# A change to a kernel

A Trainium2 kernel in raw Bass. Each change is traced through the code before it is run; then its result is given, and at the end why.

## The inputs

From the reference program:

~~~python
D_MODEL = 1024
BATCH = 1
SEQ = 256
DEPTH = 2
DEC_BATCH = 8
DEC_SEQ = 8
PAST_LEN = 2048
PAGE_SIZE = 128
D_MIX = 2 * D_MODEL
HG_WIDTH = D_MIX // 2
HG_KDIM = 128
HG_HEADS = HG_WIDTH // HG_KDIM
HG_VDIM = HG_WIDTH // HG_HEADS
HG_CHUNK = 32
LB_FLOOR = 1e-30
M_DINNER = D_MIX - HG_WIDTH
M_HEADDIM = 64
M_HEADS = M_DINNER // M_HEADDIM
M_DSTATE = 128
M_GROUPS = 2
CONV_W = 4
CONV_DIM = M_DINNER + 2 * M_GROUPS * M_DSTATE
M_CHUNK = 64
DT_MIN = 0.001
DT_MAX = 0.1
D_FF = 2816
EPS = 1e-6
PROJ_SIZES = (HG_HEADS * HG_KDIM, HG_HEADS * HG_KDIM, HG_HEADS * HG_VDIM, HG_HEADS * HG_VDIM, M_DINNER, CONV_DIM, M_HEADS)
D_PROJ = sum(PROJ_SIZES)
PROJ_SPLITS = tuple(int(s) for s in np.cumsum(PROJ_SIZES)[:-1])
kernel_name = "hymba_hgrn2_mamba2_macaron_step"
_drawn_inputs = setup_inputs
def setup_inputs(seed: int = 0) -> dict:
    key = jax.random.key(seed)
    ks = jax.random.split(key, 24)
    f32 = jnp.float32
    def nrm(k, shape, fan):
        return jax.random.normal(k, shape, f32) * (fan ** -0.5)
    def gauss(k, shape, s=1.0):
        return jax.random.normal(k, shape, f32) * s
    dt = jnp.exp(jax.random.uniform(ks[9], (DEPTH, M_HEADS), f32) * (math.log(DT_MAX) - math.log(DT_MIN)) + math.log(DT_MIN))
    return {
        "x_prompt": gauss(ks[0], (BATCH, SEQ, D_MODEL)),
        "x_sample": gauss(ks[1], (DEC_BATCH, DEC_SEQ, D_MODEL)),
        "state_hgrn": gauss(ks[2], (DEPTH, DEC_BATCH, HG_HEADS, HG_KDIM, HG_VDIM), 0.5),
        "state_ssm": gauss(ks[3], (DEPTH, DEC_BATCH, M_HEADS, M_HEADDIM, M_DSTATE), 0.5),
        "state_conv": gauss(ks[4], (DEPTH, DEC_BATCH, CONV_W - 1, CONV_DIM)),
        "w_in": nrm(ks[5], (DEPTH, D_MODEL, D_PROJ), D_MODEL),
        "hg_lb_logits": gauss(ks[6], (DEPTH, HG_HEADS * HG_KDIM)),
        "conv_w": nrm(ks[7], (DEPTH, CONV_W, CONV_DIM), CONV_W),
        "conv_b": gauss(ks[8], (DEPTH, CONV_DIM), 0.02),
        "dt_bias": dt + jnp.log(-jnp.expm1(-dt)),
        "a_log": jnp.log(jax.random.uniform(ks[10], (DEPTH, M_HEADS), f32, minval=1.0, maxval=16.0)),
        "d_skip": 1.0 + gauss(ks[11], (DEPTH, M_HEADS), 0.1),
        "hg_norm_w": 1.0 + gauss(ks[12], (DEPTH, HG_WIDTH), 0.05),
        "ssm_norm_w": 1.0 + gauss(ks[13], (DEPTH, M_DINNER), 0.05),
        "w_out": nrm(ks[14], (DEPTH, D_MIX, D_MODEL), D_MIX),
        "ffn1_w_gate": nrm(ks[15], (DEPTH, D_MODEL, D_FF), D_MODEL),
        "ffn1_w_up": nrm(ks[16], (DEPTH, D_MODEL, D_FF), D_MODEL),
        "ffn1_w_down": nrm(ks[17], (DEPTH, D_FF, D_MODEL), D_FF),
        "ffn2_w_gate": nrm(ks[18], (DEPTH, D_MODEL, D_FF), D_MODEL),
        "ffn2_w_up": nrm(ks[19], (DEPTH, D_MODEL, D_FF), D_MODEL),
        "ffn2_w_down": nrm(ks[20], (DEPTH, D_FF, D_MODEL), D_FF),
        "norm_gain": 1.0 + gauss(ks[21], (DEPTH, 6, D_MODEL), 0.05),
    }
def setup_inputs(seed=0):
    import zlib
    import numpy as np
    out = dict(_drawn_inputs(seed))
    spreads = {}
    factors = {}
    for name, (base, spread) in spreads.items():
        noise = np.random.default_rng([zlib.crc32(name.encode()), seed]).standard_normal(out[name].shape)
        drawn = base * np.exp(spread * noise) if base else spread * noise
        out[name] = __import__('jax').numpy.asarray(drawn.astype(out[name].dtype))
    for name, factor in factors.items():
        out[name] = (out[name] * factor).astype(out[name].dtype)
    return out
~~~

## The kernel

This version passes the check below. Parts that the changes do not touch are left out, as marked.

~~~python
from contextlib import ExitStack
import concourse.bass as bass
from concourse import mybir
F32 = mybir.dt.float32
F32R = mybir.dt.float32r
I32 = mybir.dt.int32
U8 = mybir.dt.uint8
ACT = mybir.ActivationFunctionType
ALU = mybir.AluOpType
ds = bass.ds
P = 128
LAYERS = 2
D = 1024
DT_ = D // P
SEQ = 256
NB, SL = 8, 8
NS = NB * SL
T = SEQ + NS
FF = 2816
FT = FF // P
KD = 128
HH_ = 8
HG = 4
MH, HD = 16, 64
PAIRS = MH // 2
CT = 12
# ... lines 27 to 55 left out
TILES = ((0, 128), (128, 128), (256, 64))
TURNS = (0, 2, 1)
# ... lines 58 to 63 left out
    def __init__(self, ctx, nc, name, per_layer, before=0):
        self.sem = ctx.enter_context(nc.semaphore(name))
        self.per_layer, self.before = per_layer, before
    def after(self, l, n):
        return l * self.per_layer + (n + self.before)
# ... lines 69 to 71 left out
def build(nc, a, o, ctx):
    base = (nc.sbuf_base + 31) // 32 * 32
    top = nc.sbuf_usable_end
    def place(name, shape, dtype, at):
        size = 4 if dtype in (F32, F32R, I32) else 1
        n = size
        for s in shape[1:]:
            n *= s
        assert at + n <= top, (name, at + n, top)
        return nc.alloc_sbuf_tensor_at(name, shape, dtype, offset=at), (at + n + 31) // 32 * 32
# ... lines 82 to 94 left out
    IDENT, at = place("IDENT", [P, P], F32, at)
# ... lines 96 to 121 left out
    XROW, e = place("XROW", [P, 3, D], F32, arena)
# ... lines 123 to 132 left out
    IBK, e = place("IBK", [NS, NB], I32, e)
    FB, e = place("FB", [NS, 2, NB], F32, e)
# ... lines 135 to 158 left out
    QM, _ = place("QM", [P, 2, HG, P], F32, e)
    VF0, e = place("VF0", [P, HG, T], F32, e)
# ... lines 161 to 167 stand in the diff
    VM, e = place("VM", [NS, NB // 2, KD], F32, e)
    YT, e = place("YT", [P, 2, KD], F32, e)
# ... lines 170 to 174 left out
    APC, e1 = place("APC", [P, 3, HG, 32], F32, e1)
# ... lines 176 to 186 left out
    XC, e = place("XC", [P, CT, T], F32, e)
    Z, _ = place("Z", [P, PAIRS, T], F32, at_hl + 8 * T * 4)
    at_dtx = e
    DTX, e = place("DTX", [P, 3, MH * HD], F32, e)
    BTOK, ebt = place("BTOK", [P, 3, 2 * P], F32, e)
# ... lines 192 to 196 left out
    SIN2, e6 = place("SIN2", [P, NB, KD], F32, at_acc)
    WXB, e6 = place("WXB", [P, MH * HD], F32, e6)
    assert e6 <= at_acc + 2 * 4 * XBW * 4
# ... lines 200 to 204 left out
    BMK, eco = place("BMK", [NS, NB // 2, P], F32, eco)
    assert eco <= at_hh + tail
    WX, e3 = place("WX", [P, 3, MH * HD], F32, at_xb)
# ... lines 208 to 214 stand in the diff
    YX, e4 = place("YX", [P, 2, 2, HD], F32, at_xh)
    SP, e4 = place("SP", [P, 2, P], F32, e4)
# ... lines 217 to 219 left out
    SQS, _ = place("SQS", [P, PAIRS, T], F32, at_xb)
    PS = ctx.enter_context(nc.psum_tensor("PS", [P, 8, 512], F32))
# ... lines 222 to 225 left out
    def sig(name, per_layer=0, before=0):
        return Signal(ctx, nc, name, per_layer, before)
    consts_done = sig("consts_done")
    iota_done = sig("iota_done")
# ... lines 230 to 236 stand in the diff
    lb_exp = sig("lb_exp")
    const_step = sig("const_step")
# ... lines 239 to 262 left out
    fk_ready = sig("fk_ready", 2 * 8)
    q_ready = sig("q_ready", 1 + 2)
# ... lines 265 to 277 stand in the diff
    ktok_ready = sig("ktok_ready", 2 * 3)
    sp1_ready = sig("sp1_ready", 2)
# ... lines 280 to 283 left out
    hs_in = tuple(sig(f"hs_in{s}", 2 * 16 * n) for s, n in enumerate(SLOT_HEADS))
    hs_stored = tuple(sig(f"hs_stored{s}", 2 * 16 * n, 16) for s, n in enumerate(SLOT_HEADS))
# ... lines 286 to 326 left out
    csturn_ready = sig("csturn_ready", 1)
    co_ready = sig("co_ready", 1)
    co_stored = sig("co_stored", 32)
    xturn_ready = sig("xturn_ready", 3)
# ... lines 331 to 336 stand in the diff
    ht1p_ready = sig("ht1p_ready", 1)
    ht1_ready = sig("ht1_ready", 1)
    span_ready = sig("span_ready", 2 * PAIRS)
    seg_ready = sig("seg_ready", PAIRS)
    e_ready = sig("e_ready", 4 * PAIRS)
    st_ready = sig("st_ready", 2 * PAIRS)
    ms_in = tuple(sig(f"ms_in{s}", 16 * n) for s, n in enumerate((3, 3, 2)))
    ms_stored = tuple(sig(f"ms_stored{s}", 16 * n, 16) for s, n in enumerate((3, 3, 2)))
# ... lines 345 to 351 stand in the diff
    ydone = sig("ydone", PAIRS)
    tri8p_step = sig("tri8p_step")
    supd_ready = sig("supd_ready", PAIRS)
    sdecayed = sig("sdecayed", PAIRS)
    spn_ready = sig("spn_ready", PAIRS)
    ssm_new = sig("ssm_new", PAIRS)
# ... lines 358 to 364 left out
    ysn_ready = sig("ysn_ready", PAIRS)
# ... lines 366 to 375 left out
    @block.sync
# ... lines 377 to 383 stand in the diff
            src = w[ds(l, 1), :, ds(c0, 256)].rearrange("o (k p) c -> p (o k) c", p=P)
            sp.dma_start(RAW[:, slot, :].rearrange("p (k c) -> p k c", c=256), src).then_inc(raw_landed[slot].sem, 16)
        def fetch_rows(l, w, u, r0):
            slot, n, _ = u
            sp.wait_ge(lo_ready.sem, lo_ready.after(l, n) + (1 - 2))
            src = w[ds(l, 1), ds(r0, 256), :].rearrange("o (k p) c -> p (o k) c", p=P)
            sp.dma_start(RAW[:, slot, :].rearrange("p (k c) -> p k c", c=D), src).then_inc(raw_landed[slot].sem, 16)
# ... lines 391 to 398 left out
        def ssm_state_in(l, i):
            sp.wait_ge(ms_stored[i % 3].sem, ms_stored[i % 3].after(l, i // 3 * 16))
            sp.dma_start(SIN[i % 3][:],
                         a["state_ssm"][ds(l, 1), :, 2 * i:2 * i + 2].rearrange("o b h p n -> (h p) (o b) n")
                         ).then_inc(ms_in[i % 3].sem, 16)
        def ssm_states_out(l, i):
            sp.wait_ge(spn_ready.sem, spn_ready.after(l, i + 1))
            sp.dma_start(o["ssm_prompt"][ds(l, 1), 0, 2 * i:2 * i + 2].rearrange("o h p n -> (o h p) n"),
                         SP[:, i % 2, :]).then_inc(sp_stored[i % 2].sem, 16)
            sp.wait_ge(ssm_new.sem, ssm_new.after(l, i + 1))
            sp.dma_start(o["ssm_sample"][ds(l, 1), :, 2 * i:2 * i + 2].rearrange("o b h p n -> (h p) (o b) n"),
                         SIN[i % 3][:]).then_inc(ms_stored[i % 3].sem, 16)
        for l in range(LAYERS):
# ... lines 412 to 420 left out
            for s in hs_stored:
                sp.wait_ge(s.sem, s.after(l, s.per_layer))
# ... lines 423 to 426 left out
            sp.wait_ge(xc_ready.sem, xc_ready.after(l, 2))
# ... lines 428 to 438 left out
        for c in range(4):
            d = slice(2 * P * c, 2 * P * c + 2 * P)
            sp.wait_ge(yout_ready.sem, 2 * c + 2)
            sp.dma_start(o["y_prompt"][0, :, d].rearrange("(n p) d -> p n d", p=P), YROW[:, 0:2, d]).then_inc(y_stored.sem, 16)
            sp.dma_start(o["y_sample"].rearrange("b t d -> (b t) d")[:, d], YROW[0:NS, 2, d]).then_inc(y_stored.sem, 16)
        sp.wait_ge(y_stored.sem, 128)
    @block.gpsimd
    def _(pool):
        nc.gpsimd.iota(IT[:], pattern=[[1, P]], base=0, channel_multiplier=0).then_inc(iota_done.sem, 1)
        nc.gpsimd.iota(IS[:], pattern=[[0, P]], base=0, channel_multiplier=1).then_inc(iota_done.sem, 1)
        nc.gpsimd.iota(IBK[:], pattern=[[-SL, NB]], base=0, channel_multiplier=1).then_inc(iota_done.sem, 1)
        nc.gpsimd.memset(WDT[:, :, MH:32], 0.0).then_inc(wdt_zero.sem, 1)
        pool.wait_ge(const_step.sem, 8)
        nc.gpsimd.tensor_tensor(DSEL[:], IDENT[:, 0:MH], IDENT[:, 32:32 + MH], ALU.add).then_inc(dsel_ready.sem, 1)
        for j in (2, 3):
            pool.wait_ge(dsel_ready.sem, j - 1)
            nc.gpsimd.tensor_tensor(DSEL[:], DSEL[:], IDENT[:, 32 * j:32 * j + MH], ALU.add).then_inc(dsel_ready.sem, 1)
        def blocked(src, n):
            return (src.rearrange("p (o v) -> p o v", o=1).broadcast_to([NS, NB // 2, n]),
                    BLK4[:].rearrange("p (b o) -> p b o", o=1).broadcast_to([NS, NB // 2, n]))
        def parted_queries(l, g):
# ... lines 460 to 462 left out
            for r in range(2):
                c = slice(SL * r, SL * r + SL)
                nc.gpsimd.tensor_copy(
                    QM[:, r].rearrange("p h (j c) -> p h j c", c=32)[:, :, :, c],
                    W[:, 0, :, SEQ:T].rearrange("p h (j c) -> p h j c", c=2 * SL)[:, :, :, c]).then_inc(qm_ready.sem, 1)
        def hgrn(l, g):
# ... lines 469 to 474 left out
            nc.gpsimd.tensor_tensor(SUF[:], one, one, ALU.mult).then_inc(hgz_ready.sem, 1)
# ... lines 476 to 481 stand in the diff
                    pool.wait_ge(upd_ready.sem, upd_ready.after(l, g * 4 + h))
                if g == 1 and h == 0:
                    pool.wait_ge(ohl_ready.sem, ohl_ready.after(l, 1))
                nc.gpsimd.tensor_tensor(VM[:], *blocked(VTOK[0:NS, 2, h * KD:(h + 1) * KD], KD),
# ... lines 486 to 492 left out
                nc.gpsimd.tensor_tensor(
                    s[:], s[:],
                    PROJ[g][0][:, h, SEQ + SL - 1:T:SL].rearrange("p (b o) -> p b o", o=1).broadcast_to([P, NB, KD]),
                    ALU.mult).then_inc(decayed.sem, 1)
        def blocked_keys(g):
            nc.gpsimd.tensor_tensor(
                BMK[:], BTOK[0:NS, 2, g * P:(g + 1) * P].rearrange("p (o v) -> p o v", o=1).broadcast_to([NS, NB // 2, P]),
                BLK4[:].rearrange("p (b o) -> p b o", o=1).broadcast_to([NS, NB // 2, P]), ALU.mult).then_inc(bmk_ready.sem, 1)
        def mamba(l):
            pool.wait_ge(xb_ready.sem, xb_ready.after(l, 12))
            pool.wait_ge(upd_ready.sem, upd_ready.after(l, 8))
            nc.gpsimd.tensor_tensor(CS[:, :, 0:3], XB[:, :, SEQ:PADP],
                                    ONES[:, 0:1].rearrange("p (a b) -> p a b", a=1).broadcast_to([P, CT, 3]),
                                    ALU.mult).then_inc(cs_ready.sem, 1)
            nc.gpsimd.tensor_copy(
                CS[:, :, 3:27].rearrange("p c (b j) -> p c b j", j=3),
                XB[:, :, PADP:].rearrange("p c (b j) -> p c b j", j=PADS)[:, :, :, SL:]).then_inc(cs_ready.sem, 1)
            pool.wait_ge(hs_stored[2].sem, hs_stored[2].after(l, 32))
            nc.gpsimd.memset(CM[:], 0.0).then_inc(cm_ready.sem, 1)
            pool.wait_ge(cm_ready.sem, cm_ready.after(l, 1))
            pool.wait_ge(rem_ready.sem, rem_ready.after(l, 3))
            pool.wait_ge(xc_ready.sem, xc_ready.after(l, 6))
            for r in range(2):
                c = slice(SL * r, SL * r + SL)
# ... lines 517 to 522 stand in the diff
                nc.gpsimd.tensor_tensor(
                    WX[0:tn, n, :].rearrange("p (h d) -> p h d", d=HD),
                    DTX[0:tn, n, :].rearrange("p (h d) -> p h d", d=HD),
                    REM[0:tn, n, :].rearrange("p (h o) -> p h o", o=1).broadcast_to([tn, MH, HD]),
                    ALU.mult).then_inc(wx_ready.sem, 1)
                if j == 0:
                    nc.gpsimd.tensor_tensor(
                        WXB[:].rearrange("p (h d) -> p h d", d=HD), DTX[:, 0, :].rearrange("p (h d) -> p h d", d=HD),
                        REM[:, 3, :].rearrange("p (h o) -> p h o", o=1).broadcast_to([P, MH, HD]), ALU.mult).then_inc(wx_ready.sem, 1)
# ... lines 532 to 534 left out
            for i in range(PAIRS):
# ... lines 536 to 562 left out
    def _(act):
        def copy(out, in_, scale=1.0):
            return nc.scalar.activation(out, in_, ACT.Copy, scale=scale)
        def split_hi(l, u):
# ... lines 567 to 569 left out
            copy(WH[:, slot, :], RAW[:, slot, :]).then_inc(hi_ready.sem, 1)
# ... lines 571 to 586 left out
        for s in (s2_stored, *hs_stored, *ms_stored, *sp_stored):
            copy(FREE[:], EPST[:]).then_inc(s.sem, 16)
            act.wait_ge(s.sem, 16)
        for n in (0, 2):
            t0, tn = TILES[n]
# ... lines 592 to 598 left out
        def inverse_root(l, n, to, ps):
# ... lines 600 to 602 left out
            nc.scalar.activation(RINV[:], RINV[:], ACT.Exp, scale=-0.5).then_inc(rinv_ready.sem, 1)
        def pre_norm(l, i):
            to, ready = (HH, ah_ready) if i == 1 else (XH, xh_ready)
            for n, k in enumerate(ENTRY):
                x_of(l, i, n)
                copy(to[:, k], X[:, k], gain(l, 2 * i, k)).then_inc(ready.sem, 1)
# ... lines 609 to 611 left out
            if l == 0 and i == 0:
                nc.scalar.activation(LBW[:, 3:5], LBW[:, 3:5], ACT.Exp).then_inc(lb_exp.sem, 1)
                nc.scalar.activation(PALL[:, :, C_A:C_A + MH], PALL[:, :, C_A:C_A + MH], ACT.Exp).then_inc(lb_exp.sem, 1)
            inverse_root(l, 2 * i + 1, RINV[:], PS[:, 7, 0:T])
            if i == 1:
                split_hi(l, ahead(unit(U_IN)))
                for c in range(4):
                    act.wait_ge(xn_ready.sem, xn_ready.after(l, 2 * c + 2))
                    copy(XH[:, 2 * c:2 * c + 2], XN[:, 2 * c:2 * c + 2]).then_inc(xh_ready.sem, 1)
# ... lines 621 to 629 left out
        def ffn(l, f, up, down):
            def pair(j, par, gate, up_):
# ... lines 632 to 637 left out
                copy(HH[:, ds(j * 2 - 22 * f, 2), :], HF[:, par]).then_inc(hh_ready.sem, 1)
# ... lines 639 to 647 left out
            copy(HH[:, 20:22, :], HF[:, 0]).then_inc(hh_ready.sem, 1)
# ... lines 649 to 662 left out
        def projected(l, g, c):
# ... lines 664 to 680 left out
            elif c < 4:
                if g == 0 and c == 2:
                    return
                copy(qf[:, h], ps, QSCALE).then_inc(q_ready.sem, 1)
            elif c < 6:
                copy(vf[:, h], ps).then_inc(v_ready.sem, 1)
# ... lines 687 to 690 left out
        def conv_input(l, j):
# ... lines 692 to 695 left out
            copy(XB[:, 2 * j:2 * j + 2, CW - 1:PADP], PS[:, 6:8, 0:SEQ]).then_inc(xb_ready.sem, 1)
            copy(XB[:, 2 * j:2 * j + 2, PADP:].rearrange("p c (b j) -> p c b j", j=PADS)[:, :, :, CW - 1:],
                 PS[:, 6:8, SEQ:T].rearrange("p c (b j) -> p c b j", j=SL)).then_inc(xb_ready.sem, 1)
            split_hi(l, ahead(u))
        def values(l, g):
            for j, n in enumerate(TURNS):
                tn = TILES[n][1]
                act.wait_ge(vturn_ready.sem, vturn_ready.after(l, g * 3 + j + 1))
                copy(VTOK[0:tn, n, :], PS[0:tn, 4 + j % 2, :]).then_inc(vtok_ready.sem, 1)
# ... lines 705 to 713 left out
        def conv_silu(l, q):
            act.wait_ge(tap_ready.sem, tap_ready.after(l, 12 * q + 12))
            nc.scalar.activation(XC[:, 4 * q:4 * q + 4, 0:SEQ], ACC[q][:, :, 0:SEQ], ACT.Silu).then_inc(xc_ready.sem, 1)
            nc.scalar.activation(
                XC[:, 4 * q:4 * q + 4, SEQ:].rearrange("p c (b j) -> p c b j", j=SL),
                ACC[q][:, :, PADP:].rearrange("p c (b j) -> p c b j", j=PADS)[:, :, :, 0:SL], ACT.Silu).then_inc(xc_ready.sem, 1)
# ... lines 720 to 724 left out
            split_hi(l, ahead(u))
        def tops(l, g):
# ... lines 727 to 744 stand in the diff
                    if half and j <= LAST_UNIT[g]:
                        projected(l, 1, j) if g == 0 else conv_input(l, j) if j < 6 else gate(l, 0)
# ... lines 747 to 756 left out
            if g == 1:
                act.wait_ge(cturn_ready.sem, cturn_ready.after(l, 1))
                for c in range(3):
                    copy(XB[:, c::3, PADP:].rearrange("p q (b j) -> p q b j", j=PADS)[:, :, :, 0:CW - 1],
                         PS[:, 5, c * 96:(c + 1) * 96].rearrange("p (b j q) -> p q b j", b=NB, q=4)).then_inc(pads_ready.sem, 1)
            for j, n in enumerate(TURNS):
                tn = TILES[n][1]
                act.wait_ge(kturn_ready.sem, kturn_ready.after(l, g * 3 + j + 1))
                copy(KTOK[0:tn, n, :], PS[0:tn, j, :]).then_inc(ktok_ready.sem, 1)
# ... lines 766 to 768 left out
            copy(S1[:], PS[:, 4, :].rearrange("p (h v) -> p h v", v=KD)).then_inc(s1_ready.sem, 1)
# ... lines 770 to 788 left out
            nc.scalar.activation(RTO[:], RTO[:], ACT.Exp, scale=-0.5).then_inc(orinv_ready.sem, 1)
# ... lines 790 to 797 left out
            copy(HH[:, 4 * g:4 * g + 4, :], SQO[:]).then_inc(ohh_ready.sem, 1)
# ... lines 799 to 801 left out
        def softplus(l):
            nc.scalar.preload_act_table_set("natural_log_exp_and_others")
            for f in range(2):
                for r, n in ROWS:
                    if f == 0:
                        act.wait_ge(dt_step.sem, dt_step.after(l, 4))
                        nc.scalar.activation(DTW[r, 2, n], DTW[r, 1, n], ACT.Exp).then_inc(dt_exp.sem, 1)
# ... lines 809 to 811 left out
        def mamba(l):
# ... lines 813 to 816 left out
            for k, (r, n) in enumerate(ROWS):
                nc.scalar.activation(REM[r, n], PS[r, 1, 0:48].rearrange("p (n h) -> p n h", h=MH)[:, n], ACT.Exp).then_inc(rem_ready.sem, 1)
            nc.scalar.activation(REM[:, 3], PS[:, 1, 48:64], ACT.Exp).then_inc(rem_ready.sem, 1)
            nc.scalar.activation(ECX[:], PS[:, 1, 80:144].rearrange("p (n c) -> p n c", c=32)[:, :, 0:MH], ACT.Exp).then_inc(ecx_ready.sem, 1)
            for r in (slice(0, MH), slice(32, 32 + MH)):
                copy(CUMT[r, :], PS[r, 0, 0:T]).then_inc(cum_ready.sem, 1)
            for r, n in ROWS:
                copy(CUMS[r, n], PS[r, 1, 64:112].rearrange("p (n h) -> p n h", h=MH)[:, n]).then_inc(cum_ready.sem, 1)
# ... lines 825 to 829 left out
            act.wait_ge(csturn_ready.sem, csturn_ready.after(l, 1))
            copy(CO[:].rearrange("p (b c) -> p b c", b=3), PS[0:27, 0:3, :]).then_inc(co_ready.sem, 1)
# ... lines 832 to 834 left out
            def decays(i):
                act.wait_ge(span_ready.sem, span_ready.after(l, 2 * i + 1))
# ... lines 837 to 843 stand in the diff
                for h in range(2):
                    r = slice(HD * h, HD * h + HD)
                    nc.scalar.activation(DEC[r, i % 2], PS[r, 4 + h, SEQ + SL - 1:T:SL], ACT.Exp).then_inc(e_ready.sem, 1)
            def tokens(j):
# ... lines 848 to 850 left out
                copy(BTOK[0:tn, n, :], PS[0:tn, 5 if j == 1 else 2, 0:2 * P]).then_inc(btok_ready.sem, 1)
# ... lines 852 to 860 left out
            copy(HT1[:].rearrange("p (g c) -> p g c", g=2), PS[:, 4:6, :]).then_inc(ht1_ready.sem, 1)
            nc.scalar.preload_act_table_set("exp_and_others")
            act.wait_ge(ecx_ready.sem, ecx_ready.after(l, 1))
            for i in range(PAIRS):
# ... lines 865 to 867 left out
                copy(HTS[:].rearrange("p (c b) n -> p c (b n)", c=2), PS[:, 6:8, :]).then_inc(hts_ready.sem, 1)
                act.wait_ge(yx_raw.sem, yx_raw.after(l, i + 1))
                if i:
                    act.wait_ge(y_ready.sem, y_ready.after(l, i))
                for s in range(2):
                    for h in range(2):
                        c = P * s + HD * h
                        copy(YX[:, s, h], PS[:, 1, c:c + HD], ECX[:, s, 2 * i + h:2 * i + h + 1]).then_inc(yx_ready.sem, 1)
                act.wait_ge(sp_stored[i % 2].sem, sp_stored[i % 2].after(l, i // 2 * 16))
                copy(SP[:, i % 2], PS[:, 1, 2 * P:3 * P]).then_inc(spn_ready.sem, 1)
                if i + 1 < PAIRS:
# ... lines 879 to 890 left out
            nc.scalar.activation(SQS[:, 0:2], SQS[:, 0:2], ACT.Exp, scale=-0.5).then_inc(srinv_ready.sem, 1)
            split_hi(l, unit(U_OUT + 2))
            act.wait_ge(co_stored.sem, co_stored.after(l, 32))
            for c in range(4):
# ... lines 895 to 897 left out
                copy(HH[:, 8 + 2 * c:10 + 2 * c, :], Z[:, 2 * c:2 * c + 2]).then_inc(yh_ready.sem, 1)
# ... lines 899 to 922 left out
        for c in range(4):
            d = slice(2 * P * c, 2 * P * c + 2 * P)
            act.wait_ge(yout_turned.sem, c + 1)
            copy(YROW[:, 0:2, d], PS[:, 2 * c, :].rearrange("p (n d) -> p n d", n=2)).then_inc(yout_ready.sem, 1)
            copy(YROW[0:NS, 2, d], PS[0:NS, 2 * c + 1, 0:2 * P]).then_inc(yout_ready.sem, 1)
    @block.vector
    def _(dve):
        V = nc.vector
# ... lines 931 to 951 left out
        V.tensor_scalar(IDENT[:], FIT[:], 0.0, None, ALU.is_equal).then_inc(const_step.sem, 1)
# ... lines 953 to 955 left out
        V.scalar_tensor_tensor(TRI8[:], FIX[0:NS, 0:NS], 8.0, TRI[0:NS, 0:NS], ALU.is_lt, ALU.mult).then_inc(const_step.sem, 1)
        V.scalar_tensor_tensor(USTR8[:], FIX[0:NS, 0:NS], 8.0, USTR[0:NS, 0:NS], ALU.is_lt, ALU.mult).then_inc(const_step.sem, 1)
# ... lines 958 to 960 left out
        V.tensor_copy(TRI8P[:].rearrange("p (j c) -> p j c", c=32)[:, :, 0:2 * SL],
                      TRI8[:].rearrange("p (j c) -> p j c", c=2 * SL)).then_inc(tri8p_step.sem, 1)
# ... lines 963 to 965 left out
        V.tensor_copy(MASK[:, 0], IDENT[:]).then_inc(const_step.sem, 1)
        V.tensor_tensor(MASK[:, 1:8], FGE[:, 0:7], FGE[:, 1:8], ALU.subtract).then_inc(const_step.sem, 1)
        V.tensor_scalar(FB[:, 0], IBK[:], 0.0, None, ALU.is_ge).then_inc(const_step.sem, 1)
        V.tensor_scalar(FB[:, 1], IBK[:], float(SL), None, ALU.is_ge).then_inc(const_step.sem, 1)
# ... lines 970 to 978 left out
        t0, tn = TILES[1]
# ... lines 980 to 990 left out
        for h in range(2):
            r = slice(HD * h, HD * h + HD)
            V.tensor_copy(PALL[r, :, C_DSK:C_DSK + PAIRS], pc[r, 2, :, h::2]).then_inc(params_done.sem, 1)
# ... lines 994 to 1099 left out
        def halves(buf, m):
# ... lines 1101 to 1103 left out
            v = buf[:, :, 0:SEQ].rearrange("p h (n two m) -> p h n two m", two=2, m=m)
# ... lines 1105 to 1107 left out
        def pick(l, g, i):
            b = 3 * (i % 2)
            q = V.copy_predicated(APC[:, 0:2].rearrange("p n h t -> p (n h) t"), MASKC[:, i:i + 1, :].broadcast_to([P, 2 * HG, 32]),
                                  PS[:, b, 0:2 * HG * 32].rearrange("p (h t) -> p h t", t=32))
            if i < 4:
                q = V.copy_predicated(APC[0:NS, 2], MASKC[0:NS, i:i + 1, :].broadcast_to([NS, HG, 32]),
                                      PS[0:NS, b, 2 * HG * 32:3 * HG * 32].rearrange("p (h t) -> p h t", t=32))
# ... lines 1115 to 1122 left out
        def older_tap(l, q, j):
            for c in range(4):
# ... lines 1125 to 1128 left out
                    dve.wait_ge(tap_ready.sem, tap_ready.after(l, 12 * q + 4 * (j - 1) + c + 1))
                acc = ACC[q][:, c, 0:CVW]
# ... lines 1131 to 1137 stand in the diff
                dve.wait_ge(q_first.sem, q_first.after(l, 1))
            w1, w2 = halves(W[:, 1], 1)
# ... lines 1140 to 1239 left out
        def spans(l, i):
            dve.wait_ge(seg_ready.sem, seg_ready.after(l, i + 1))
# ... lines 1242 to 1251 stand in the diff
        def mamba(l):
            for q in (1, 2):
# ... lines 1254 to 1257 left out
            for j, n in enumerate(TURNS):
# ... lines 1259 to 1261 left out
                V.tensor_tensor(DTX[0:tn, n, :].rearrange("p (h d) -> p h d", d=HD),
                                PS[0:tn, b:b + 2, :].rearrange("p b (h d) -> p (b h) d", d=HD),
                                DTT[0:tn, n, :].rearrange("p (h o) -> p h o", o=1).broadcast_to([tn, MH, HD]),
# ... lines 1265 to 1273 left out
            def weigh(i):
                g = i // 4
                dve.wait_ge(e_ready.sem, e_ready.after(l, 4 * i + 1))
# ... lines 1277 to 1283 stand in the diff
                if i + 1 < PAIRS:
                    spans(l, i + 1)
# ... lines 1286 to 1289 left out
                if i + 1 < PAIRS:
# ... lines 1291 to 1293 left out
                dve.wait_ge(y_ready.sem, y_ready.after(l, i + 1))
                V.scalar_tensor_tensor(XC[:, i], XC[:, i], col(C_DSK + i), PS[:, 0, 0:T], ALU.mult, ALU.add).then_inc(ydone.sem, 1)
            dve.wait_ge(z_ready.sem, z_ready.after(l, 4))
            dve.wait_ge(ydone.sem, ydone.after(l, PAIRS))
            for g in range(2):
                V.tensor_tensor(Z[:, 4 * g:4 * g + 4], XC[:, 4 * g:4 * g + 4], Z[:, 4 * g:4 * g + 4], ALU.mult).then_inc(yz_ready.sem, 1)
# ... lines 1300 to 1307 left out
            for k in range(PAIRS):
# ... lines 1309 to 1359 left out
    def _(pe):
        def hold_clock(bank, count):
            for _ in range(count):
                q = pe.matmul(PS[:, bank, T:T + P], IDENT[:], IDENT[:], start=True, stop=True)
# ... lines 1364 to 1366 left out
        for _ in range(2):
# ... lines 1368 to 1374 stand in the diff
            q.then_inc(x_turned.sem, 1)
        pe.wait_ge(params_in.sem, 16 * 9)
        for l in range(LAYERS):
            pe.transpose(PS[:, 6, l * NROW_A:(l + 1) * NROW_A], PROWA[:, l, :], IDENT[0:NROW_A, 0:NROW_A])
            pe.transpose(PS[:, 7, l * 48:(l + 1) * 48], PROWB[:, l, :], IDENT[0:48, 0:48])
# ... lines 1380 to 1490 left out
        def turn(src, n, bank, sem):
            t0, tn = TILES[n]
# ... lines 1493 to 1532 left out
        def hgrn(l, g):
# ... lines 1534 to 1566 left out
            if g == 1:
                for c in range(3):
                    q = pe.transpose(PS[:, 5, c * 96:(c + 1) * 96], CROW[:, c * P:(c + 1) * P], IDENT[0:96, 0:96])
# ... lines 1570 to 1581 stand in the diff
                    pe.wait_ge(pads_ready.sem, pads_ready.after(l, 3))
                for h in range(HG):
                    c = slice(h * KD, (h + 1) * KD)
                    q = pe.matmul(PS[:, 4 + n, c], KTOK[:, n, c], VTOK[:, n, c], start=True, stop=True)
                q.then_inc(s.sem, 1)
            pe.wait_ge(s1_ready.sem, s1_ready.after(l, g + 1))
            for h in range(HG):
                c = slice(h * KD, (h + 1) * KD)
                s = h % 3
                pe.wait_ge(hs_in[s].sem, hs_in[s].after(l, 16 * (g * SLOT_HEADS[s] + h // 3 + 1)))
# ... lines 1592 to 1598 stand in the diff
                    for j in range(4):
                        p = slice(32 * j, 32 * j + 32)
                        q = pe.matmul(PS[p, h, T:T + P], QM[:, r, h, p], HSIN[g][s][:, 2 * j + r], start=False, stop=(r == 1),
                                      skip_group_check=True)
# ... lines 1603 to 1614 left out
                pe.matmul(PS[:, h, SEQ:T].rearrange("p (j c) -> p j c", c=2 * SL), YT[:, h % 2],
                          IDENT[:].rearrange("p (j c) -> p j c", c=32)[:, :, 0:2 * SL], start=False, stop=True,
                          skip_group_check=True).then_inc(o_ready.sem, 1)
# ... lines 1618 to 1631 left out
        def mamba(l):
# ... lines 1633 to 1663 left out
            q.then_inc(csturn_ready.sem, 1)
# ... lines 1665 to 1667 left out
            def turned(j):
                t0, tn = TILES[TURNS[j]]
                b, bb = (3, 5) if j == 1 else (0, 2)
                for k in range(10):
                    c = (k % 4) * P
                    q = pe.transpose(PS[0:tn, (b + k // 4) if k < 8 else bb, c:c + P], XC[:, k, t0:t0 + tn], IDENT[:])
# ... lines 1674 to 1686 left out
            for j, n in enumerate(TURNS):
                t0, tn = TILES[n]
                b, c = ((6, 0), (6, 2 * P), (7, 0))[j]
                for g in range(2):
                    q = pe.matmul(PS[0:tn, b, c + g * P:c + g * P + tn], XC[:, 8 + g, t0:t0 + tn], XC[:, 10 + g, t0:t0 + tn],
# ... lines 1692 to 1694 left out
            pe.wait_ge(wx_ready.sem, wx_ready.after(l, 1))
            pe.wait_ge(dtx_ready.sem, dtx_ready.after(l, 2))
            pe.wait_ge(btok_ready.sem, btok_ready.after(l, 2))
            for g in range(2):
                q = pe.matmul(PS[:, 4 + g, :], BTOK[:, 0, g * P:(g + 1) * P], WX[:, 0, g * 512:(g + 1) * 512], start=True, stop=True)
            q.then_inc(ht1p_ready.sem, 1)
# ... lines 1701 to 1706 stand in the diff
                pe.wait_ge(ms_in[i % 3].sem, ms_in[i % 3].after(l, (i // 3 + 1) * 16))
                if i:
                    pe.wait_ge(hts_ready.sem, hts_ready.after(l, i))
# ... lines 1710 to 1715 stand in the diff
                for b in range(2):
# ... lines 1717 to 1730 stand in the diff
                if i == 0:
                    pe.wait_ge(cm_ready.sem, cm_ready.after(l, 3))
# ... lines 1733 to 1735 left out
                        q = pe.matmul(PS[p, 1, P:2 * P], CM[:, g, r, p], HTS[:, 2 * j + r], start=(r == 0), stop=(r == 1))
                q.then_inc(yx_raw.sem, 1)
# ... lines 1738 to 1756 stand in the diff
            by_rows(l, unit(U_OUT), 0, first=True)
            pe.wait_ge(sqssum_ready.sem, sqssum_ready.after(l, 4))
            for g in range(2):
                for b, t, n in SPARE:
                    q = pe.matmul(PS[:, b + 2 * g, T:T + n], ONES[:], SQS[:, 4 * g, t:t + n], start=False, stop=True,
                                  skip_group_check=True)
# ... lines 1763 to 1785 left out
        for c in range(4):
            pe.wait_ge(x_ready.sem, x_ready.after(LAYERS, 0) - 6 + 2 * c)
            for kk in range(2):
                for n, (t0, tn) in enumerate(TILES):
                    d = n * 2 * P + kk * P if n < 2 else kk * P
                    q = pe.transpose(PS[0:tn, 2 * c + n // 2, d:d + P], X[:, 2 * c + kk, t0:t0 + tn], IDENT[:])
            q.then_inc(yout_turned.sem, 1)
_INS = ("x_prompt", "x_sample", "state_hgrn", "state_ssm", "state_conv", "w_in", "hg_lb_logits", "conv_w", "conv_b",
# ... lines 1794 to 1809 left out
    return tuple(r.results[0][name] for name, _ in _OUTS)
~~~

## The check

Each version is built for the chip and then run in the instruction-level simulator with its race detector on. The run must end, and the outputs must be finite and agree with the reference within bounds. A version can fail by a data race, a semaphore race, a deadlock, NaN or inf, wrong values, a read of memory that it has not written, or a refusal by the build. The simulator fills memory that was never written with NaN and refuses most reads of bytes that still belong to an earlier tile.

## Change 1, to the kernel above

~~~diff
--- before.py
+++ after.py
@@ -161,7 +161,7 @@
     PROJ = ((PRE0, KF0, QF0, VF0, GO0), (PRE1, KF1, QF1, VF1, GO1))
     at_apr = e
     APR, e = place("APR", [P, 2, HG, P], F32, e)
-    ASM, e = place("ASM", [NS, HG, NS], F32, e)
+    ASM, e = place("ASM", [P, HG, NS], F32, e)
     VTOK, e = place("VTOK", [P, 3, HG * KD], F32, e)
     at_ktok = e
     KTOK, e = place("KTOK", [P, 3, HG * KD], F32, e)
@@ -208,7 +208,7 @@
     HT1, e3 = place("HT1", [P, MH * HD], F32, e3)
     assert e3 <= at_xb + CT * XBW * 4
     ST, _ = place("ST", [P, 2, 2, 2, P], F32, ebt)
-    STS, e7 = place("STS", [NS, 2, 2, NS], F32, e6)
+    STS, e7 = place("STS", [P, 2, 2, NS], F32, e6)
     DEC, e7 = place("DEC", [P, 2, NB], F32, e7)
     ECX, e7 = place("ECX", [P, 2, MH], F32, e7)
     assert e7 <= at_acc + 2 * 4 * XBW * 4
@@ -230,7 +230,7 @@
     params_in = sig("params_in")
     params_turned = sig("params_turned")
     params_done = sig("params_done")
-    x_rows_in = tuple(sig(f"x_rows_in{n}") for n in range(3))
+    x_rows_in = tuple(sig(f"x_rows_in{n}") for n in range(2))
     bank_free = sig("bank_free", 6)
     x_turned = sig("x_turned")
     lb_step = sig("lb_step")
@@ -265,13 +265,12 @@
     q_first = sig("q_first", 1)
     v_ready = sig("v_ready", 2 * 2)
     go_ready = sig("go_ready", 2 * 2)
-    hgz_ready = sig("hgz_ready", 2 * 4)
+    hgz_ready = sig("hgz_ready", 2 * 5)
     w_ready = sig("w_ready", 2 * 16)
     tree_ready = sig("tree_ready", 2 * 14)
     score_ready = sig("score_ready", 2 * 8)
     picked = sig("picked", 2 * TREE_END)
-    spread_ready = sig("spread_ready", 2 * 6)
-    tops_ready = sig("tops_ready", 2 * 3)
+    apr_ready = sig("apr_ready", 2 * 9)
     vturn_ready = sig("vturn_ready", 2 * 3)
     vtok_ready = sig("vtok_ready", 2 * 3)
     kturn_ready = sig("kturn_ready", 2 * 3)
@@ -331,6 +330,7 @@
     dtx_ready = sig("dtx_ready", 3)
     btok_ready = sig("btok_ready", 3)
     g_ready = sig("g_ready", 2)
+    st_used = sig("st_used", PAIRS)
     gm_ready = sig("gm_ready", 3)
     wx_ready = sig("wx_ready", 4)
     bmk_ready = sig("bmk_ready", 2)
@@ -345,7 +345,7 @@
     hts_turned = sig("hts_turned", PAIRS)
     hts_ready = sig("hts_ready", PAIRS)
     y_ready = sig("y_ready", PAIRS)
-    cm_ready = sig("cm_ready", 3)
+    cm_ready = sig("cm_ready", 5)
     ecx_ready = sig("ecx_ready", 1)
     yx_raw = sig("yx_raw", PAIRS)
     yx_ready = sig("yx_ready", 4 * PAIRS)
@@ -377,7 +377,7 @@
     def _(sp):
         for n in range(2):
             sp.dma_start(XROW[:, n, :], a["x_prompt"][0, n * P:(n + 1) * P, :]).then_inc(x_rows_in[n].sem, 16)
-        sp.dma_start(XROW[0:NS, 2, :], a["x_sample"].rearrange("b t d -> (b t) d")).then_inc(x_rows_in[2].sem, 16)
+        sp.dma_start(XROW[0:NS, 2, :], a["x_sample"].rearrange("b t d -> (b t) d")).then_inc(x_rows_in[1].sem, 16)
         def fetch_columns(l, w, u, c0):
             slot, n, _ = u
             sp.wait_ge(lo_ready.sem, lo_ready.after(l, n) + (1 - 2))
@@ -476,6 +476,9 @@
             nc.gpsimd.memset(APR[:], 0.0).then_inc(hgz_ready.sem, 1)
             nc.gpsimd.memset(ASM[:], 0.0).then_inc(hgz_ready.sem, 1)
             nc.gpsimd.memset(APC[:], 0.0).then_inc(hgz_ready.sem, 1)
+            pool.wait_ge(hgz_ready.sem, hgz_ready.after(l, g * 5 + 4))
+            nc.gpsimd.memset(VTOK[NS:P, 2, :], 0.0).then_inc(hgz_ready.sem, 1)
+            pool.wait_ge(hgz_ready.sem, hgz_ready.after(l, g * 5 + 5))
             for h in range(HG):
                 pool.wait_ge(vtok_ready.sem, vtok_ready.after(l, g * 3 + 2))
                 if h:
@@ -517,6 +520,12 @@
                 nc.gpsimd.tensor_copy(
                     CM[:, :, r].rearrange("p g (j c) -> p g j c", c=32)[:, :, :, c],
                     XC[:, 10:12, SEQ:T].rearrange("p g (j c) -> p g j c", c=2 * SL)[:, :, :, c]).then_inc(cm_ready.sem, 1)
+            pool.wait_ge(csturn_ready.sem, csturn_ready.after(l, 1))
+            pool.wait_ge(cm_ready.sem, cm_ready.after(l, 3))
+            nc.gpsimd.memset(DTX[NS:P, 2, :], 0.0).then_inc(cm_ready.sem, 1)
+            pool.wait_ge(cm_ready.sem, cm_ready.after(l, 4))
+            nc.gpsimd.memset(STS[NS:P], 0.0).then_inc(cm_ready.sem, 1)
+            pool.wait_ge(cm_ready.sem, cm_ready.after(l, 5))
             for j, n in enumerate(TURNS):
                 tn = TILES[n][1]
                 pool.wait_ge(dtx_ready.sem, dtx_ready.after(l, j + 1))
@@ -727,18 +736,18 @@
             act.wait_ge(picked.sem, picked.after(l, (g + 1) * TREE_END))
             for j in range(4):
                 p = slice(32 * j, 32 * j + 32)
-                copy(APR[p, :, :, p].rearrange("p n h t -> p (n h) t"), APC[p, 0:2].rearrange("p n h t -> p (n h) t")).then_inc(spread_ready.sem, 1)
+                copy(APR[p, :, :, p].rearrange("p n h t -> p (n h) t"), APC[p, 0:2].rearrange("p n h t -> p (n h) t")).then_inc(apr_ready.sem, 1)
             for j in range(2):
                 p = slice(32 * j, 32 * j + 32)
-                copy(ASM[p, :, p], APC[p, 2]).then_inc(spread_ready.sem, 1)
+                copy(ASM[p, :, p], APC[p, 2]).then_inc(apr_ready.sem, 1)
             act.wait_ge(score_ready.sem, score_ready.after(l, g * 8 + 7))
             for j in (0, 2):
                 p, c = slice(32 * j, 32 * j + 32), slice(32 * j + 32, 32 * j + 64)
                 copy(APR[p, :, :, c].rearrange("p n h t -> p (n h) t"),
-                     PS[p, 0, 0:2 * HG * 32].rearrange("p (h t) -> p h t", t=32)).then_inc(tops_ready.sem, 1)
+                     PS[p, 0, 0:2 * HG * 32].rearrange("p (h t) -> p h t", t=32)).then_inc(apr_ready.sem, 1)
             act.wait_ge(score_ready.sem, score_ready.after(l, g * 8 + 8))
             copy(APR[0:64, :, :, 64:P].rearrange("p n h t -> p (n h) t"),
-                 PS[0:64, 3, :].rearrange("p (h t) -> p h t", t=64)).then_inc(tops_ready.sem, 1)
+                 PS[0:64, 3, :].rearrange("p (h t) -> p h t", t=64)).then_inc(apr_ready.sem, 1)
         def hgrn(l, g):
             def beside(place):
                 for j, half in HALVES[place]:
@@ -837,7 +846,7 @@
                 nc.scalar.activation(ST[:, i % 2].rearrange("p n h t -> p (n h t)"), ST[:, i % 2].rearrange("p n h t -> p (n h t)"), ACT.Exp
                                      ).then_inc(e_ready.sem, 1)
                 act.wait_ge(span_ready.sem, span_ready.after(l, 2 * i + 2))
-                nc.scalar.activation(STS[:, i % 2].rearrange("p h t -> p (h t)"), STS[:, i % 2].rearrange("p h t -> p (h t)"), ACT.Exp
+                nc.scalar.activation(STS[0:NS, i % 2].rearrange("p h t -> p (h t)"), STS[0:NS, i % 2].rearrange("p h t -> p (h t)"), ACT.Exp
                                      ).then_inc(e_ready.sem, 1)
                 if i > 1:
                     act.wait_ge(sdecayed.sem, sdecayed.after(l, i - 1))
@@ -1131,7 +1140,7 @@
                 V.scalar_tensor_tensor(acc, XB[:, k, j:j + CVW], col(C_CW + CT * j + k), acc, ALU.mult, ALU.add).then_inc(tap_ready.sem, 1)
         def first_weighted(l, g):
             pre, kf, qf = PROJ[g][0:3]
-            dve.wait_ge(hgz_ready.sem, hgz_ready.after(l, g * 4 + 4))
+            dve.wait_ge(hgz_ready.sem, hgz_ready.after(l, g * 5 + 5))
             dve.wait_ge(fk_ready.sem, fk_ready.after(l, g * 8 + 8))
             dve.wait_ge(q_ready.sem, q_ready.after(l, 2 * g + 1))
             if g == 0:
@@ -1242,10 +1251,10 @@
             if i == 0:
                 dve.wait_ge(cum_ready.sem, cum_ready.after(l, 4))
             if i > 1:
-                dve.wait_ge(y_ready.sem, y_ready.after(l, i - 1))
+                dve.wait_ge(st_used.sem, st_used.after(l, i - 1))
             for n, (t0, tn) in enumerate(TILES):
                 for h in range(2):
-                    q = V.tensor_scalar(ST[:, i % 2, n, h] if n < 2 else STS[:, i % 2, h], PS[0:tn, 4 + h, t0:t0 + tn],
+                    q = V.tensor_scalar(ST[:, i % 2, n, h] if n < 2 else STS[0:NS, i % 2, h], PS[0:tn, 4 + h, t0:t0 + tn],
                                         CUMS[0:tn, n, 2 * i + h:2 * i + h + 1], 0.0, ALU.subtract, ALU.min)
                 if n:
                     q.then_inc(span_ready.sem, 1)
@@ -1277,7 +1286,7 @@
                 s = ST[:, i % 2]
                 V.tensor_tensor(s, s, GM[:, 0:2, g:g + 1, :].broadcast_to([P, 2, 2, P]), ALU.mult).then_inc(st_ready.sem, 1)
                 dve.wait_ge(e_ready.sem, e_ready.after(l, 4 * i + 2))
-                s = STS[:, i % 2]
+                s = STS[0:NS, i % 2]
                 V.tensor_tensor(s, s, GM[0:NS, 2, g:g + 1, 0:NS].broadcast_to([NS, 2, NS]), ALU.mult).then_inc(st_ready.sem, 1)
             weigh(0)
             for i in range(PAIRS):
@@ -1368,7 +1377,7 @@
             pe.matmul(PS[:, 5, 0:8], ONES[:], ONES[:, 0:8], start=True, stop=True).then_inc(unit_done.sem, 1)
         pe.wait_ge(consts_done.sem, 1)
         for n, (t0, tn) in enumerate(TILES):
-            pe.wait_ge(x_rows_in[n].sem, 16)
+            pe.wait_ge(x_rows_in[min(n, 1)].sem, 32 if n else 16)
             for k in range(DT_):
                 c = (k % 4) * P
                 q = pe.transpose(PS[:, 2 * n + k // 4, c:c + tn], XROW[0:tn, n, k * P:(k + 1) * P], IDENT[0:tn, 0:tn])
@@ -1570,12 +1579,11 @@
                 q.then_inc(cturn_ready.sem, 1)
             beside(7)
             pe.wait_ge(w_ready.sem, w_ready.after(l, g * 16 + 16))
-            pe.wait_ge(tops_ready.sem, tops_ready.after(l, g * 3 + 2))
+            pe.wait_ge(apr_ready.sem, apr_ready.after(l, g * 9 + 8))
             for j, n in enumerate(TURNS):
                 turn(W[:, 1], n, j, kturn_ready)
             beside(8)
-            pe.wait_ge(spread_ready.sem, spread_ready.after(l, g * 6 + 6))
-            pe.wait_ge(tops_ready.sem, tops_ready.after(l, g * 3 + 3))
+            pe.wait_ge(apr_ready.sem, apr_ready.after(l, g * 9 + 9))
             for n, s in enumerate((sp1_ready, sp2_ready)):
                 pe.wait_ge(ktok_ready.sem, ktok_ready.after(l, g * 3 + 2 * n + 1))
                 if g == 1:
@@ -1592,7 +1600,9 @@
                 pe.matmul(PS[:, h, 0:P], VTOK[:, 0, c], APR[:, 0, h], start=True, stop=True)
                 pe.matmul(PS[:, h, P:SEQ], VTOK[:, 1, c], APR[:, 1, h], start=False, stop=False, skip_group_check=True)
                 pe.matmul(PS[:, h, P:SEQ], S1[:, h], W[:, 0, h, P:SEQ], start=False, stop=True, skip_group_check=True)
-                pe.matmul(PS[:, h, SEQ:T], VTOK[0:NS, 2, c], ASM[:, h], start=False, stop=False, skip_group_check=True)
+                if h == 0:
+                    pe.wait_ge(hgz_ready.sem, hgz_ready.after(l, g * 5 + 5))
+                pe.matmul(PS[:, h, SEQ:T], VTOK[:, 2, c], ASM[:, h], start=False, stop=False, skip_group_check=True)
                 if h == 0:
                     pe.wait_ge(qm_ready.sem, qm_ready.after(l, 3 * g + 3))
                 for r in range(2):
@@ -1701,6 +1711,13 @@
             pe.wait_ge(gm_ready.sem, gm_ready.after(l, 3))
             pe.wait_ge(btok_ready.sem, btok_ready.after(l, 3))
             pe.wait_ge(dtx_ready.sem, dtx_ready.after(l, 3))
+            def weighted_back(i):
+                pe.wait_ge(yx_ready.sem, yx_ready.after(l, 4 * i + 4))
+                pe.matmul(PS[:, 0, P:SEQ], YX[:, 0].rearrange("p h d -> p (h d)"), IDENT[:], start=False, stop=True,
+                          skip_group_check=True)
+                pe.matmul(PS[:, 0, SEQ:T].rearrange("p (j c) -> p j c", c=2 * SL), YX[:, 1].rearrange("p h d -> p (h d)"),
+                          IDENT[:].rearrange("p (j c) -> p j c", c=32)[:, :, 0:2 * SL], start=False, stop=True,
+                          skip_group_check=True).then_inc(y_ready.sem, 1)
             for i in range(PAIRS):
                 g = i // 4
                 cc = slice(i * P, (i + 1) * P)
@@ -1710,6 +1727,15 @@
                 for b in range(NB):
                     q = pe.transpose(PS[:, 6 + b // 4, (b % 4) * P:(b % 4 + 1) * P], SIN[i % 3][:, b], IDENT[:])
                 q.then_inc(hts_turned.sem, 1)
+                if i:
+                    weighted_back(i - 1)
+                    pe.wait_ge(spn_ready.sem, spn_ready.after(l, i))
+                else:
+                    pe.wait_ge(ht1_ready.sem, ht1_ready.after(l, 1))
+                    pe.wait_ge(wx_ready.sem, wx_ready.after(l, 4))
+                pe.matmul(PS[:, 1, 2 * P:3 * P], WXB[:, cc], BTOK[:, 0, g * P:(g + 1) * P], start=True, stop=False)
+                pe.matmul(PS[:, 1, 2 * P:3 * P], WX[:, 1, cc], BTOK[:, 1, g * P:(g + 1) * P], start=False, stop=True)
+                pe.matmul(PS[:, 1, 0:P], XC[:, 10 + g, P:SEQ], HT1[:, cc], start=True, stop=True)
                 pe.wait_ge(bmk_ready.sem, bmk_ready.after(l, g + 1))
                 if i:
                     pe.wait_ge(ssm_new.sem, ssm_new.after(l, i))
@@ -1717,14 +1743,6 @@
                     r = slice(32 * b, 32 * b + 32)
                     q = pe.matmul(PS[:, 2 + b, :], WX[r, 2, cc], BMK[r].rearrange("p b n -> p (b n)"), start=True, stop=True)
                 q.then_inc(supd_ready.sem, 1)
-                if i:
-                    pe.wait_ge(spn_ready.sem, spn_ready.after(l, i))
-                else:
-                    pe.wait_ge(ht1_ready.sem, ht1_ready.after(l, 1))
-                    pe.wait_ge(wx_ready.sem, wx_ready.after(l, 4))
-                pe.matmul(PS[:, 1, 2 * P:3 * P], WXB[:, cc], BTOK[:, 0, g * P:(g + 1) * P], start=True, stop=False)
-                pe.matmul(PS[:, 1, 2 * P:3 * P], WX[:, 1, cc], BTOK[:, 1, g * P:(g + 1) * P], start=False, stop=True)
-                pe.matmul(PS[:, 1, 0:P], XC[:, 10 + g, P:SEQ], HT1[:, cc], start=True, stop=True)
                 if i + 1 < PAIRS:
                     running_sums(i + 1)
                 pe.wait_ge(hts_ready.sem, hts_ready.after(l, i + 1))
@@ -1738,19 +1756,16 @@
                 pe.wait_ge(st_ready.sem, st_ready.after(l, 2 * i + 2))
                 if i:
                     pe.wait_ge(ydone.sem, ydone.after(l, i))
+                else:
+                    pe.wait_ge(cm_ready.sem, cm_ready.after(l, 5))
                 for n, (t0, tn) in enumerate(TILES):
-                    for h in range(2):
-                        c = (2 * i + h) * HD
-                        pe.matmul(PS[HD * h:HD * h + HD, 0, t0:t0 + tn], DTX[0:tn, n, c:c + HD],
-                                  ST[:, i % 2, n, h] if n < 2 else STS[:, i % 2, h], start=(n == 0), stop=(n == 0),
-                                  skip_group_check=True)
-                pe.wait_ge(yx_ready.sem, yx_ready.after(l, 4 * i + 2))
-                pe.matmul(PS[:, 0, P:SEQ], YX[:, 0].rearrange("p h d -> p (h d)"), IDENT[:], start=False, stop=True,
-                          skip_group_check=True)
-                pe.wait_ge(yx_ready.sem, yx_ready.after(l, 4 * i + 4))
-                pe.matmul(PS[:, 0, SEQ:T].rearrange("p (j c) -> p j c", c=2 * SL), YX[:, 1].rearrange("p h d -> p (h d)"),
-                          IDENT[:].rearrange("p (j c) -> p j c", c=32)[:, :, 0:2 * SL], start=False, stop=True,
-                          skip_group_check=True).then_inc(y_ready.sem, 1)
+                    for j in range(4):
+                        c = 2 * i * HD + 32 * j
+                        q = pe.matmul(PS[32 * j:32 * j + 32, 0, t0:t0 + tn], DTX[:, n, c:c + 32],
+                                      ST[:, i % 2, n, j // 2] if n < 2 else STS[:, i % 2, j // 2], start=(n == 0), stop=(n == 0),
+                                      skip_group_check=True)
+                q.then_inc(st_used.sem, 1)
+            weighted_back(PAIRS - 1)
             pe.wait_ge(ohl_ready.sem, ohl_ready.after(l, 2))
             pe.wait_ge(ydone.sem, ydone.after(l, PAIRS))
             pe.wait_ge(spn_ready.sem, spn_ready.after(l, PAIRS))
~~~

### Trace

1. The hunks in order.
 - ASM and STS grow from NS to P partitions, with the same bytes per partition.
 - `x_rows_in` goes from three semaphores to two; the sample load joins `x_rows_in[1]`, and PE waits 16, 32, 32.
 - `hgz_ready` goes from 4 to 5 per group; `spread_ready` (6) and `tops_ready` (3) merge into `apr_ready` (9).
 - `st_used` is new, and `cm_ready` goes from 3 to 5.
 - Pool gains memsets of VTOK[64:128, 2], DTX[64:128, 2] and STS[64:128].
 - ACT and DVE slice STS to 0:NS. `spans` waits on `st_used` instead of `y_ready`.
 - In hgrn, PE contracts VTOK and ASM over 128 rows after an `hgz_ready` wait.
 - In mamba, PE defers the YX matmuls (`weighted_back`), moves the three bank 1 matmuls above `supd`, and splits the bank 0 products into four 32-column tiles.

2. Space. ASM is 4*64*4 = 1024 bytes per partition and STS is 2*2*64*4 = 1024, both before and after. `place` counts only `shape[1:]`, so no offset moves and no assert changes.

3. `x_rows_in`. Index 0 receives one DMA (16). Index 1 receives two (32), and PE waits 16 for n=0 and 32 for n=1 and n=2. Could 16 mixed increments from two DMAs satisfy a wait early? The danger the Trainium skill describes ("DMA: Bandwidth & Descriptors") is an intermediate value met by either DMA; 32 is the full total of both, so no partial mixture meets it. Closed.

4. `apr_ready`. ACT increments 4 (APR diagonal), 2 (ASM), 2 (tops from bank 0), then 1 (bank 3), which is 9. The wait `g * 9 + 8` comes before PE turns W into banks 0 to 2, and the two bank 0 reads are numbers 7 and 8. The wait `g * 9 + 9` covers the bank 3 read and all of APR and ASM. For l=1, g=1 the last value is 18+18 = 36. All increments come from one engine whose queue the Trainium skill calls strict FIFO, and the first six precede the tops in program order anyway. The stronger waits add no cycle: the ACT copies need `picked`, which DVE raises after PE's scores, and `score_ready`, which PE supplies before them.

5. `hgz_ready`. The printed Pool increments are SUF, APR, ASM and APC (4). Then `pool.wait_ge(hgz_ready.sem, ... g * 5 + 4)`, the VTOK memset (5), and a wait for 5. Layer 1, group 1 ends at 20. DVE's `first_weighted` waits for `g * 5 + 5`, and the Pool memset waits on nothing new from DVE, so there is no loop.

6. VTOK rows 64 to 127, tile 2. Are they finite when `pe.matmul(PS[:, h, SEQ:T], VTOK[:, 2, c], ASM[:, h], ...)` reads them? ACT writes `VTOK[0:tn, n, :]` with tn=64, so only the memset fills them, and PE waits for 5 at h=0. ASM's upper rows come from `memset(ASM[:])`, now over P partitions; ACT later writes partitions 0:64 only. Zero times zero adds nothing.
 Could the group 1 memset overtake group 0's matmul? The read of VTOK[:, 2] is the very instruction that reads ASM, and the ASM memset two instructions earlier on Pool must already be ordered after that read. The VTOK memset follows ASM's completion through the wait for 4. What else occupies VTOK's bytes before group 0 lies in unprinted placements; the printed lines show no conflict.

7. `cm_ready`. CM memset 1, two copies 3, wait 3, DTX memset 4, wait 4, STS memset 5, wait 5. PE's CM wait is `after(l, 3)`, and all increments are Pool's. For DTX and STS, PE waits `after(l, 5)` at i=0, before the first product. STS is placed from `at_acc`, behind SIN2 and WXB; Pool has already waited for `xc_ready.after(l, 6)`, ACT's last conv SiLU. The DTX memset also waits `csturn_ready`, so PE has finished the CS transposes. DVE writes DTX[0:64, 2] and STS[0:64], on other partitions. The other aliases of DTX are unprinted.
 Does the `csturn_ready` wait close a cycle? Its producer needs `cs_ready`, which Pool raises earlier in `mamba`; wx and bmk are consumed later on PE. No printed cycle. All new memsets start at partition 64 in SBUF and span 64 partitions.

8. The 32-column split. For pair i, c = 128i + 32j: j=0,1 are head 2i and j=2,3 are head 2i+1, matching `ST[..., j // 2]` and output partitions 32j. At i=7, j=3, c = 992 and ends at 1024. The n=0 matmul has start=True in each quadrant, so it clears bank 0's bits there and sets columns 0:128. For n=1,2 the bits are clear, so they overwrite columns 128:256 and 256:320. Each j clears only its own quadrant, so no tile wipes a neighbour. The tiles are column tiles with full rows, which the Trainium skill's page on PSUM allows in one bank.

9. `weighted_back`. It adds onto bank 0, columns P:T, with start=False. Between the products of pair i-1 and it stand only waits and eight transposes into banks 6 and 7, so the bits remain set. It waits `yx_ready` 4(i-1)+4 = 4i, all four copies of pair i-1. The final pair is served by `weighted_back(PAIRS - 1)`, waiting 32 and raising `y_ready` to 8.

10. YX and bank 0 reuse. ACT at pair i waits `y_ready.after(l, i)` before overwriting YX; PE raises it in iteration i, before `yx_raw` of i. DVE reads bank 0 for pair i-1 after that `y_ready`, and PE rewrites bank 0 only after `ydone.after(l, i)`. Closed for i=1 and i=7 alike.

11. ST reuse. `spans(i)` for i>1 waits `st_used` i-1, the completion of pair i-2, which last used slot i%2. The increment is on that pair's last product, and matmuls complete in program order. At i=2 it waits 1 and at i=7 it waits 6. YX matmuls read neither ST nor STS, so dropping `y_ready` exposes nothing there.

12. Bank 1 moved up. At i>0 the wait `spn_ready` i follows ACT's YX and SP reads of bank 1 in FIFO order. At i=0 `ht1_ready`, `wx_ready` 4 and `dtx_ready` 3 are met first, and the last covers DVE's read of banks 0 and 1. `supd` keeps its `bmk_ready` and `ssm_new` waits for banks 2 and 3. WX[:, 2] is covered by `wx_ready` 4, waited for before it now.

13. Deadlock search, middle trip i=3. PE needs `ms_in` of pair 3 (store of pair 0) and `hts_ready` 3 (ACT trip 2). It then needs `yx_ready` 12 (ACT trip 2, after PE's trip 2 `yx_raw` and `y_ready` 2) and `spn_ready` 3, with `sp_stored` from pair 0. `st_ready` 8 comes from `weigh(3)`, fed by `spans(3)` on `st_used` 2 and by ACT's decays. DVE then waits `y_ready` 3, given early in PE trip 3, before PE asks for `ydone` 3. Every edge points backwards. DVE's last trip waits `y_ready` 8, which the tail call gives before PE waits `ydone` 8.

14. Weighing. No printed line leads to a failure. The riskiest access is PE's read of DTX and STS rows 64 to 127, closed by `pe.wait_ge(cm_ready.sem, cm_ready.after(l, 5))`; beside it stand the early memsets into overlaid space, whose aliases are partly unprinted. The forecast is a pass, with a residual chance of a race through such an alias.

Verdict before the run: it passes the check (chance of passing: 82 in 100).

### Result

The version passed the check.

## Why change 1 passed

A near version failed with a semaphore race:

~~~text
SemaphoreRace: PE (I-5013) waits for semaphore $106 x_rows_in1 >= 16, which can be met by SP (I-161) (incremented it to 16) and also by SP (I-162) (incremented it to 32): on hardware the wait may pass after either.
~~~

From that version to this one:

~~~diff
--- before.py
+++ after.py
@@ -1378,5 +1378,5 @@
         pe.wait_ge(consts_done.sem, 1)
         for n, (t0, tn) in enumerate(TILES):
-            pe.wait_ge(x_rows_in[min(n, 1)].sem, 16 * max(n, 1))
+            pe.wait_ge(x_rows_in[min(n, 1)].sem, 32 if n else 16)
             for k in range(DT_):
                 c = (k % 4) * P
~~~

The easiest place to break was the merge of two input loads onto one semaphore. The prompt rows of tile 1 and the sample rows now both do `.then_inc(x_rows_in[1].sem, 16)`, with nothing making SP wait between them. The sum is 32, and `pe.wait_ge(x_rows_in[min(n, 1)].sem, 32 if n else 16)` asks tiles 1 and 2 for that full sum. Tile 0 asks for 16 on `x_rows_in[0]`, which one load alone raises.

The near version had `16 * max(n, 1)`, which gives 16, 16, 32. At n=1 PE waited for 16 on the shared semaphore. The message names that wait and both SP increments, to 16 and to 32: either load could meet it, so PE could transpose `XROW[0:tn, 1, ...]` before its rows landed. The n=2 wait was already 32; only n=1 differs.

The deciding rule is in the message. The Trainium skill's DMA page agrees: the increments of two DMAs in flight on one semaphore mix, so a partial total does not show which has landed. The kernel before the change gave each of the three loads its own semaphore and waited 16 on each. A chip run of either version is not run.

The trace in hindsight. The forecast was right. Step 3 decided it: it recounts the waits as 16, 32, 32 and closes the doubt on "32 is the full total of both". Step 14 ranks DTX and STS rows 64 to 127 as riskiest, while the near run broke at the step 3 place. Steps 6 and 7 left unprinted aliases of VTOK and DTX open; the pass settles them for the simulator only. Step 13 leans on left-out lines: where `weigh` and ACT's `decays` are called for later pairs. Step 12 does too, for the bank that DVE's DTX product reads. The finished run settles the deadlock doubt in the simulator.

To carry over. When two DMAs that nothing orders are merged onto one semaphore, work out the wait value for every loop trip and check that each reader, the first load's included, waits for the sum of both increments.
